# A change to a kernel

A Trainium2 kernel in raw Bass. Each change is traced through the code before it is run; then its result is given, and at the end why.

## The inputs

From the reference program:

~~~python
D_MODEL = 1024
BATCH = 1
SEQ = 256
DEPTH = 1
GRID_W = 64
MEM_LEN = 256
MEM_HEADS = 4
MEM_HEAD_DIM = 128
HEAD_DIM = 64
NA_HEADS = 8
NA_WIN_ROWS = 8
NA_WIN_COLS = 16
DIL_GROUPS = ((128, 1), (512, 4), (2048, 16))
DIL_HEADS_PER_GROUP = 4
DIL_HEADS = DIL_HEADS_PER_GROUP * len(DIL_GROUPS)
DIL_BLOCK = 128
T5_BUCKETS = 32
T5_MAX_DIST = 1024
N_EXPERTS = 32
TOP_K = 4
D_FF = D_MODEL
SWIGLU_ALPHA = 1.702
SWIGLU_LIMIT = 7.0
MOE_BLOCK = 128
RMS_EPS = 1e-6
NEG_INF = -1e30
N_BRANCH = 3
WIDTH_A = NA_HEADS * HEAD_DIM
WIDTH_B = DIL_HEADS * HEAD_DIM
WIDTH_B_OUT = DIL_HEADS_PER_GROUP * HEAD_DIM
WIDTH_C = MEM_HEADS * MEM_HEAD_DIM
IN_COLS = 3 * WIDTH_A + 3 * WIDTH_B + WIDTH_C + N_BRANCH * D_MODEL
kernel_name = "hybrid_gated_na_dilated_mem_moe_encoder"
_drawn_inputs = setup_inputs
def setup_inputs(seed: int = 0) -> dict:
    key = jax.random.key(seed)
    ks = jax.random.split(key, 24)
    f32 = jnp.float32
    nrm = lambda k, shape, s: jax.random.normal(k, shape, f32) * s
    L = DEPTH
    return {
        "x": nrm(ks[0], (BATCH, SEQ, D_MODEL), 1.0),
        "mem": nrm(ks[1], (BATCH, MEM_LEN, D_MODEL), 1.0),
        "attn_norm_g": 1.0 + nrm(ks[2], (L, D_MODEL), 0.02),
        "mem_norm_g": 1.0 + nrm(ks[3], (L, D_MODEL), 0.02),
        "w_in": nrm(ks[4], (L, D_MODEL, IN_COLS), D_MODEL ** -0.5),
        "w_mem_kv": nrm(ks[5], (L, D_MODEL, 2 * WIDTH_C), D_MODEL ** -0.5),
        "na_rpb": nrm(ks[6], (L, NA_HEADS, 2 * NA_WIN_ROWS - 1, 2 * NA_WIN_COLS - 1), 0.2),
        "t5_rel_bias": nrm(ks[7], (T5_BUCKETS, DIL_HEADS), 0.2),
        "w_branch_a": nrm(ks[8], (L, WIDTH_A, D_MODEL), WIDTH_A ** -0.5),
        "w_branch_b": nrm(ks[9], (L, WIDTH_B_OUT, D_MODEL), WIDTH_B_OUT ** -0.5),
        "w_branch_c": nrm(ks[10], (L, WIDTH_C, D_MODEL), WIDTH_C ** -0.5),
        "w_out": nrm(ks[11], (L, D_MODEL, D_MODEL), D_MODEL ** -0.5),
        "ffn_norm_g": 1.0 + nrm(ks[12], (L, D_MODEL), 0.02),
        "router_w": nrm(ks[13], (L, D_MODEL, N_EXPERTS), D_MODEL ** -0.5),
        "router_b": nrm(ks[14], (L, N_EXPERTS), 0.01),
        "expert_w_gate_up": nrm(ks[15], (L, N_EXPERTS, D_MODEL, 2 * D_FF), D_MODEL ** -0.5),
        "expert_b_gate_up": nrm(ks[16], (L, N_EXPERTS, 2 * D_FF), 0.02),
        "expert_w_down": nrm(ks[17], (L, N_EXPERTS, D_FF, D_MODEL), D_FF ** -0.5),
        "expert_b_down": nrm(ks[18], (L, N_EXPERTS, D_MODEL), 0.02),
        "final_norm_g": 1.0 + nrm(ks[19], (D_MODEL,), 0.02),
    }
def setup_inputs(seed=0):
    import zlib
    import numpy as np
    out = dict(_drawn_inputs(seed))
    spreads = {}
    factors = {'mem_norm_g': 5.021,
     'expert_b_gate_up': 5.124,
     'expert_b_down': 5.932,
     'final_norm_g': 8.055,
     'na_rpb': 2.867,
     't5_rel_bias': 6.426,
     'router_b': 3.416}
    for name, (base, spread) in spreads.items():
        noise = np.random.default_rng([zlib.crc32(name.encode()), seed]).standard_normal(out[name].shape)
        drawn = base * np.exp(spread * noise) if base else spread * noise
        out[name] = __import__('jax').numpy.asarray(drawn.astype(out[name].dtype))
    for name, factor in factors.items():
        out[name] = (out[name] * factor).astype(out[name].dtype)
    return out
~~~

## The kernel

This version passes the check below. Parts that the changes do not touch are left out, as marked.

~~~python
import math
from contextlib import ExitStack
import numpy as np
import concourse.bass as bass
from concourse import mybir
F32 = mybir.dt.float32
F32R = mybir.dt.float32r
I32 = mybir.dt.int32
ALU = mybir.AluOpType
ACT = mybir.ActivationFunctionType
AX_X = mybir.AxisListType.X
P = 128
D = 1024
KC = D // P
S = 256
T = S // P
MEM = 256
GRID_W, WIN_COLS, WIN_ROWS = 64, 16, 8
NA_HEADS, HD = 8, 64
DIL = (1, 4, 16)
DIL_WINDOW = (128, 512, 2048)
GROUP_HEADS = 4
DIL_HEADS = GROUP_HEADS * len(DIL)
MEM_HEADS, MEM_HD = 4, 128
T5_BUCKETS, T5_MAX_DIST = 32, 1024
EXPERTS, TOP_K = 32, 4
ALPHA, LIMIT, EPS = 1.702, 7.0, 1e-6
NEG = -1e30
SENTINEL = -3e38
REPLACED = -3.2e38
NO_SLOT = 4096.0
BLK = 64
CHUNK = 2048
RING = 20
ARENA = 47600
MEM_V_SLOT, SCORE_SLOT, GATE_SLOT, QK_SLOT = 7, 8, 10, 17
FRONT_SLOT, FRONT_RING = 12, 4
HIGH_SLOTS = (11, 16)
LATE = {40: 1, 41: 0}
IMAGES = 3
EXPERT_CHUNKS = 12
MAX_OVERFLOW = S * TOP_K // BLK
REL = 2 * S
IMG = 2 * P + 2
SLOTS_W = 256
FRONT = ([("mem", i) for i in range(4)] + [("in", i) for i in (15, 16)] + [("in", i) for i in range(15)]
# ... lines 47 to 50 left out
NF = len(FRONT)
OUT0 = NF - 4
assert tuple(LATE) == (NF - 2, NF - 1)
LAST_A, ONLY_B = FRONT.index(("branch_a", 1)), FRONT.index(("branch_b", 0))
WIDE = (("mem", 2), ("in", 4), ("in", 12), ("in", 17), ("in", 19), ("in", 25))
WIDE_FIRST = [i for i, chunk in enumerate(FRONT) if chunk in WIDE]
WIDE_LAST = [i + 1 for i in WIDE_FIRST]
assert all(FRONT[i + 1] == (FRONT[i][0], FRONT[i][1] + 1) for i in WIDE_FIRST)
PLAIN = [sum(not kind.startswith("branch") for kind, _ in FRONT[:i]) for i in range(NF + 1)]
MERGE_BANK = (6, 7, 2, 3)
OUT_BANK = ((PLAIN[OUT0] % 2, (PLAIN[OUT0] + 1) % 2), (6, 7))
UNITS = [("C", 0, 0), ("C", 1, 0)] + [("A", j, 0) for j in range(4)] + [("B", j, g) for j in range(2) for g in range(3)]
NU = len(UNITS)
OUTPUT_OF = [0, 1, 2, 3, 4, 5, 6, 6, 6, 7, 7, 7]
LAST_OF_B = (8, 11)
SCALE_AT = {2: 0, 3: 1, 4: 2, 5: 3, 6: 4, 7: 5, 8: 6, 11: 7}
TURN_LAG, PV_LAG = 3, 4
WARM = 18
STEP_AFTER = {6: 0, 7: 1, 10: 2, 11: 3, 12: 4, 13: 5, 18: 6, 19: 7, 20: 8, 22: 9, 23: 10, 24: 11, 27: 12, 28: 13, 29: 14,
              30: 15}
T5_STORE_AFTER = 11
STEP_SLOT = {s: i for i, s in STEP_AFTER.items()}
DOWN_BIAS_AT = {10: (0, 0), 11: (0, 1), 12: (1, 0), 13: (1, 1)}
IMAGE_AFTER = {u: 9 if u < 2 + IMAGES else STEP_SLOT[u - IMAGES] + FRONT_RING for u in range(2, NU)}
EARLY_AFTER = {8: (0,), 12: (2,), 16: (4,), 20: (6,), 34: (8,), 36: (7,), 38: (17,)}
FIRST_LAP = {12: 38, 10: 39, 14: 40, 16: 40, 18: 40, 19: NF}
FIRST_LONG = 4
LENT_TO = 6
LENT = tuple(EXPERT_CHUNKS * LENT_TO + j for j in (1, 2, 3))
QK_DONE, QKV_DONE = {"C": 6, "A": 10, "B": 18}, {"C": 6, "A": 12, "B": 21}
QKT = {0: 8, 1: 10, 2: 12, 3: 14, 6: 16, 7: 18, 8: 20, 9: 22, 10: 0, 11: 2, 15: 4, 16: 6}
V_COL = {4: 0, 5: 256, 12: 512, 13: 768, 14: 1024}
Q_SCALE = {0: HD ** -0.5, 1: HD ** -0.5, 6: HD ** -0.5, 7: HD ** -0.5, 8: HD ** -0.5,
           15: MEM_HD ** -0.5, 16: MEM_HD ** -0.5}
GATE_BRANCH = {**{i: (1, i - 17) for i in range(17, 21)}, **{i: (0, i - 25) for i in range(25, 29)},
               **{i: (1, i - 21) for i in range(21, 25)}}
def own_parity(u):
    kind, _, g = UNITS[u]
    return kind == "B" and g > 0
def image_rows(u):
    kind, j, g = UNITS[u]
    return 2 * j if kind == "A" else NA_HEADS + g * GROUP_HEADS + 2 * j
def unit_blocks(u):
    kind, j, g = UNITS[u]
    if kind == "A":
        return 8 + j, 12 + j, 128 * j
    b = g * 2 + j
    return 16 + b, (22 + b) % 24, 512 + 128 * b
PART_PAIRS = ((0, 0), (1, 0), (0, 1))
def output_blocks(o):
    kind, j, _ = UNITS[last_unit_of(o)]
    return {"C": (4 + 2 * j, 2), "A": (8 + j, 1), "B": (j, 1)}[kind]
def gate_up_chunk(n):
    return EXPERT_CHUNKS * n - 4 if n else 0
def down_chunk(n):
    return gate_up_chunk(n + 1) + KC if n + 1 < EXPERTS else EXPERT_CHUNKS * EXPERTS - 4
def transfers():
    short, long, down = [(j, 2) for j in range(0, KC, 2)], [(0, 4), (4, 4)], [(KC, 2), (KC + 2, 2)]
    end_down = [(KC, 2), (KC + 2, 1), (KC + 3, 1)]
    first_down = [(KC + j, 1) for j in range(4)]
    order = [(0, 0, 2), (0, 2, 2), (0, 4, 2), (0, 6, 1), (0, 7, 1)]
    for n in range(1, EXPERTS):
        lent = [(0, 4), (4, 1), (5, 1), (6, 1), (7, 1)]
        order += [(n, *t) for t in (lent if n == LENT_TO else long if FIRST_LONG <= n < EXPERTS - 1 else short)]
        order += [(n - 1, *t) for t in (first_down if n == 1 else down if n < EXPERTS - 1 else end_down)]
    order += [(EXPERTS - 1, *t) for t in end_down]
    c, out = 0, {}
    for e, j, m in order:
        out[c] = (e, j, m)
        c += m
    return out
TRANSFERS = transfers()
def last_unit_of(o):
    return max(u for u in range(NU) if OUTPUT_OF[u] == o)
def build(nc, t):
# ... lines 126 to 133 left out
    t5_scratch = nc.dram_tensor("t5_scratch", [DIL_HEADS, REL], F32, kind="Internal").ap()
    with ExitStack() as ctx:
        def sb(name, shape, dt=F32):
            return ctx.enter_context(nc.sbuf_tensor(name, shape, dt))
        def sem(name):
            return ctx.enter_context(nc.semaphore(name))
        ident = sb("ident", [P, P])
# ... lines 141 to 149 left out
        earlier, ones = until_ranked[:, 256:256 + P], until_ranked[:, 256 + P:512]
# ... lines 151 to 154 left out
        rstd = sb("rstd", [P, 4, T])
# ... lines 156 to 161 left out
        def split_at(name, at, *dims):
            return nc.alloc_sbuf_tensor_at(name, [P, *dims], F32R, offset=base + 4 * at)
        def area(off, *dims):
            n = int(np.prod(dims))
            assert off + n <= ARENA
            flat = arena[:, off:off + n]
            if len(dims) == 2:
                return flat.rearrange("p (a b) -> p a b", a=dims[0])
            if len(dims) == 3:
                return flat.rearrange("p (a b c) -> p a b c", a=dims[0], b=dims[1])
            if len(dims) == 4:
                return flat.rearrange("p (a b c d) -> p a b c d", a=dims[0], b=dims[1], c=dims[2])
            return flat
# ... lines 175 to 203 left out
        def raw_of(i):
            if i in LATE:
                return late_raw[:, LATE[i], :]
            return ring[:, FRONT_SLOT + i % FRONT_RING, :]
        def high_of(i):
            return late_high[:, LATE[i], :] if i in LATE else w_high[i % 2][:]
        def low_of(i):
            return late_low[:, LATE[i], :] if i in LATE else w_low[i % FRONT_RING][:]
        def gate_cols(buf, lo, width):
            if buf:
                return gates[:, :, lo:lo + width]
            half = v[:, :, 0:512] if lo >= 512 else mv
            return half[:, :, lo % 512:lo % 512 + width]
        XT = nc.alloc_sbuf_tensor_at("gathered_T", [P, 2, KC, 2 * BLK], F32, offset=h_at)
# ... lines 218 to 220 left out
        def moe(*dims):
            at = place[0]
            place[0] += int(np.prod(dims))
            return area(at, *dims)
        x1T = xn[:].rearrange("p t c -> p (t c)").rearrange("p (k s) -> p k s", k=KC)
        P_pair, PW = moe(T, 2 * BLK), moe(T, 2 * BLK)
        WT = moe(2, S)
# ... lines 228 to 230 left out
        sig = moe(512)
# ... lines 232 to 248 left out
        final_g, far_iota, b_dn = x[:, 0, :], x[:, 1, :], x[0:EXPERTS, 1, :]
        final = xn[:]
        ps = ctx.enter_context(nc.psum_tensor("ps", [P, 8, 512], F32))
# ... lines 252 to 262 left out
        out_saved = sem("out_saved")
# ... lines 264 to 290 left out
        PW_ready, WT_ps, WT_ready = sem("PW_ready"), sem("WT_ps"), sem("WT_ready")
        gate_ready, gu_drained, sig_ready = sem("gate_ready"), sem("gu_drained"), sem("sig_ready")
        prod_ready, act_ready = sem("prod_ready"), sem("act_ready")
        aT_ps, aT_ready, y_ready = sem("aT_ps"), sem("aT_ready"), sem("y_ready")
        sums_done = sem("sums_done")
        final_ready, half_squares, half_mean = sem("final_ready"), sem("half_squares"), sem("half_mean")
        dve_chain = sem("dve_chain")
        eps_ready = sem("eps_ready")
        block = ctx.enter_context(nc.Block())
        def front_landed(eng, i):
            if i in LATE:
                eng.wait_ge(late_in[i], 16)
            else:
                eng.wait_ge(landed[FRONT_SLOT + i % FRONT_RING], 16 * (i // FRONT_RING + 1))
        def ring_slot(c):
            return c % RING
        def front_fills(r):
            return len(range(r - FRONT_SLOT, NF - len(LATE), FRONT_RING)) if FRONT_SLOT <= r < FRONT_SLOT + FRONT_RING else 0
        x_flat = x[:].rearrange("p t c -> p (t c)")
        bias_flat = bias_raw[:].rearrange("p b c -> p (b c)")
        lent_pieces = {LENT[2]: [behind_work[:, 512 * i:512 * (i + 1)] for i in range(4)],
                       LENT[0]: [bias_flat[:, 0:512], bias_flat[:, 512:1024], until_ranked[:], until_routed],
                       LENT[1]: [x_flat[:, 512 * i:512 * (i + 1)] for i in range(4)]}
        def piece(c, i):
            return lent_pieces[c][i] if c in LENT else ring[:, ring_slot(c), 512 * i:512 * (i + 1)]
        def fills_through(c):
            return front_fills(ring_slot(c)) + sum(ring_slot(b) == ring_slot(c) for b in TRANSFERS if b <= c and b not in LENT)
        ALL_CHUNKS = EXPERTS * EXPERT_CHUNKS
        def overflow_fills(j):
            return front_fills(ring_slot(j)) + sum(ring_slot(c) == ring_slot(j) for c in TRANSFERS if c not in LENT) + 1
        def by_row(dst, tt):
            return dst[:, tt, :].rearrange("p (a q) -> p a q", a=KC)
        def rows_of(src, tt):
            return src[:, tt, :].rearrange("p (q a) -> p a q", a=KC)
        def bcast(ap, axis, n):
            dims = [list(d) for d in ap.ap]
            return bass.AP(ap.tensor, ap.offset, dims[:axis] + [[0, n]] + dims[axis:])
        def reversed_tiles(ap):
            dims = [list(d) for d in ap.ap]
            step, n = dims[-1]
            return bass.AP(ap.tensor, ap.offset + (P - 1) * step, dims[:-1] + [[P * step, n // P], [-step, P]])
        def output_parts(o):
            b, n = output_blocks(o)
            src = ps[:, 4 + o % 2, 0:n * S]
            if UNITS[last_unit_of(o)][0] == "C":
                return qkP[:, b:b + 2, :], mkP[:, b - 4:b - 2, :], src.rearrange("p (h q) -> p h q", h=2)
            low = b + (4 if b >= 8 else 2)
            return (qkP[:, b, :].rearrange("p (t q) -> p t q", t=T), qkP[:, low, :].rearrange("p (t q) -> p t q", t=T),
                    reversed_tiles(src))
        @block.sync
        def _(sp):
            def load_weights(e, j, m, r):
                if j < KC:
                    src = w_gu[bass.ds(e, 1), :, j * CHUNK:(j + m) * CHUNK].rearrange("o p c -> (o p) c")
                else:
                    first = (j - KC) % 2 * CHUNK
                    src = w_dn[bass.ds(e, 1), :, (j - KC) // 2, first:first + m * CHUNK].rearrange("o p c -> (o p) c")
                sp.dma_start(ring[:, r:r + m, :].rearrange("p r c -> p (r c)"), src).then_inc(landed[r], 16)
            def lend(c, first, n, place):
                e, j, _ = TRANSFERS[c]
                src = w_gu[bass.ds(e, 1), :, j * CHUNK + 512 * first:j * CHUNK + 512 * (first + n)].rearrange("o p c -> (o p) c")
                sp.dma_start(place, src).then_inc(lent_in[c], 16)
            for tt in range(T):
                sp.dma_start(mem_raw[:, tt, :], t["mem"].rearrange("b (t p) d -> (b p) t d", p=P)[:, tt, :]).then_inc(mem_in[tt], 16)
            sp.dma_start(ident[:], t["ident"]).then_inc(first_in, 16)
            sp.dma_start(g_rows[:], t["g_rows"]).then_inc(first_in, 16)
            for i in range(NF):
# ... lines 358 to 415 left out
            def load_bias():
                for part in range(2):
                    for h in range(2):
                        row = EXPERTS * (2 * part + h)
                        sp.dma_start(bias_raw[row:row + EXPERTS], b_gu[0].rearrange("e (b h c) -> h e b c", b=2, h=2)[h]
                                     ).then_inc(bias_in, 16)
            sp.wait_ge(merged_ready, 4)
            sp.dma_start(iota, bass.AP(t["iota"].tensor, 0, [[0, P], [1, BLK]])).then_inc(iota_in, 16)
            for c, used in FIRST_LAP.items():
                if used == NF:
# ... lines 426 to 436 left out
            for c, (_, _, m) in TRANSFERS.items():
# ... lines 438 to 444 left out
                if c == gate_up_chunk(LENT_TO + 2):
                    assert c - RING + m > LENT[1]
                    sp.dma_start(b_dn, t["expert_b_down"].rearrange("l e c -> (l e) c")).then_inc(b_dn_in, 16)
                    sp.dma_start(final_g, bass.AP(t["final_norm_g"].tensor, 0, [[0, P], [1, D]])).then_inc(final_g_in, 16)
            sp.wait_ge(routed, 1)
            n_over = sp.value_load(ovf[0:1, MAX_OVERFLOW:MAX_OVERFLOW + 1], min_val=0, max_val=MAX_OVERFLOW)
            with sp.If(0 < n_over):
                sp.dma_start(far_iota, bass.AP(t["iota"].tensor, 0, [[0, P], [1, D]])).then_inc(iota_in, 16)
                with sp.Fori(0, MAX_OVERFLOW) as b:
                    with sp.If(b < n_over):
                        e_b = sp.value_load(ovf[0:1, bass.ds(b, 1)], min_val=0, max_val=EXPERTS - 1)
                        sp.wait_ge(chunk_used, b * EXPERT_CHUNKS + (NF + ALL_CHUNKS))
                        for j in range(0, EXPERT_CHUNKS, 2):
                            load_weights(e_b, j, 2, ring_slot(j))
            for tt in range(T):
                sp.wait_ge(final_ready, 2 * tt + 2)
                sp.dma_start(t["out"].rearrange("b (p t) d -> (b p) t d", p=P)[:, tt, :], final[:, tt, :]).then_inc(out_saved, 16)
            sp.wait_ge(out_saved, 32)
        @block.gpsimd
        def _(pool):
            for i in range(NF):
                if i:
                    front_landed(pool, i)
                for h in range(2):
                    half = slice(h * CHUNK // 2, (h + 1) * CHUNK // 2)
                    pool.wait_ge(high_ready, 2 * i + h + 1 if i else 2)
                    last = nc.gpsimd.tensor_tensor(low_of(i)[:, half], raw_of(i)[:, half],
                                                   high_of(i)[:, half].bitcast(F32), ALU.subtract)
                last.then_inc(low_ready, 1)
            pool.wait_ge(rstd_ready, 1)
            pool.wait_ge(parts_ps, 1)
            nc.gpsimd.tensor_scalar(by_row(xn, 0), rows_of(x, 0), rstd[:, 2, 0:1], None, ALU.mult).then_inc(normed, 1)
        @block.tensor
        def _(pe):
            def mm(out, lhsT, rhs, start, stop, **kw):
                return nc.tensor.matmul(out, lhsT, rhs, start=start, stop=stop, **kw)
            def turn(src, m, first_bank):
                pe.wait_ge(normed, m + 1)
                for k in range(KC):
                    for tt in range(T):
                        last = nc.tensor.transpose(ps[:, first_bank + k // 2, (k % 2) * S + tt * P:(k % 2) * S + (tt + 1) * P],
                                                   src[:, tt, k * P:(k + 1) * P], ident[:])
                    if k % 2:
                        last.then_inc(turned, 1)
# ... lines 489 to 491 left out
            pe.wait_ge(first_in, 32)
            nc.tensor.transpose(ps[:, 3, 0:4 * KC], g_rows[:], ident[0:4 * KC, 0:4 * KC]).then_inc(gcols_ps, 1)
            turn(mem_n, 0, 4)
            def head_scores(u):
# ... lines 496 to 564 left out
            def turn_x1(ks, tt, evacuated, at):
                pe.wait_ge(front_evac, PLAIN[OUT0] + evacuated)
                for n, k in enumerate(ks):
                    bank, col = at(n)
                    last = nc.tensor.transpose(ps[:, bank, col:col + P], x[:, tt, k * P:(k + 1) * P], ident[:])
                return last
            def router_part(s):
                pe.wait_ge(x1T_dve if s % 2 else x1T_act, s // 2 + 1)
                for k in range(2):
                    last = mm(ps[32 * s:32 * s + EXPERTS, OUT_BANK[0][1], 0:S], rw[:, 2 * s + k, :], x1T[:, 2 * s + k, :], k == 0, k == 1)
                return last
            def parts_of_chunk(i, a, k, kc):
                if a == 0 and k % (kc // 2) == 0:
                    pe.wait_ge(high_ready, 2 * i + 1 + k // (kc // 2))
                if a == 2 and k == 0:
                    pe.wait_ge(low_ready, i + 1)
            def turn_merged(q):
                pe.wait_ge(merged_ready, q + 1)
                for k in range(2):
                    for tt in range(T):
                        last = nc.tensor.transpose(ps[:, MERGE_BANK[q], k * S + tt * P:k * S + (tt + 1) * P],
                                                   xn[:, tt, (2 * q + k) * P:(2 * q + k + 1) * P], ident[:])
                last.then_inc(turned, 1)
# ... lines 588 to 712 left out
            def open_with_x(tt, hn):
                return mm(ps[:, 4 + 2 * tt + hn, :], ident[:], x[:, tt, 512 * hn:512 * (hn + 1)], True, False, skip_group_check=True)
            def open_half_with_x(half):
                cols = slice(256 * half, 256 * half + 256)
                mm(ps[:, 7, cols], ident[:], x[:, 1, 512 + 256 * half:768 + 256 * half], half == 0, False, skip_group_check=True)
# ... lines 718 to 732 left out
            open_with_x(1, 0).then_inc(sums_open, 1)
            def gather_half(half, width, bank=3):
                for k in range(4):
                    for tt in range(T):
                        last = mm(ps[:, bank, k * P:k * P + width], xn[:, tt, (4 * half + k) * P:(4 * half + k + 1) * P],
                                  P_pair[:, tt, 0:width], tt == 0, tt == T - 1)
                last.then_inc(gathered, 1)
            def scatter(wt_slot, by_bank=None):
                for tt in range(T):
                    for hn in range(2):
                        if by_bank and tt + hn:
                            last.then_inc(by_bank, 1)
                        last = mm(ps[:, 4 + 2 * tt + hn, :], WT[64 * hn:64 * hn + 64, wt_slot, tt * P:(tt + 1) * P],
                                  y_sb[64 * hn:64 * hn + 64, :], False, False, skip_group_check=True)
                if by_bank:
                    last.then_inc(by_bank, 1)
            def bias_rows(pick_slot, first=True):
                for b in range(2):
                    mm(ps[:, b, :], pick[:, pick_slot, :], bias_parts[:, b, :], first, False, skip_group_check=True)
            def gate_up(weights, k, xt, first=False):
                for b in range(2):
                    for h in range(2):
                        last = mm(ps[64 * h:64 * h + 64, b, :], xt[:, k, :],
                                  weights(2 * b + h), first, k == KC - 1,
                                  skip_group_check=True)
                last.then_inc(chunk_used, 1)
            def turn_weights():
                for tt in range(T):
                    last = nc.tensor.transpose(ps[:, 3, tt * P:(tt + 1) * P], PW[:, tt, :], ident[:])
                last.then_inc(WT_ps, 1)
            def turn_act():
                for f in range(4):
                    last = nc.tensor.transpose(ps[:, 2, f * P:(f + 1) * P], sig.rearrange("p (q f) -> p f q", f=4)[:, f, :], ident[:])
                last.then_inc(aT_ps, 1)
            def down(slot, j, bank):
                for kk in range(2):
                    k = 2 * (j - KC) + kk
                    for hn in range(2):
                        last = mm(ps[64 * hn:64 * hn + 64, bank, :], aT[:, k % 4, BLK * (k // 4):BLK * (k // 4) + BLK],
                                  ring[:, slot, kk * D + 512 * hn:kk * D + 512 * (hn + 1)],
                                  k == 0, k == KC - 1)
                last.then_inc(chunk_used, 1)
# ... lines 775 to 778 left out
            def add_down_bias(tt, hn):
                pe.wait_ge(b_dn_in, 16)
                mm(ps[:, 4 + 2 * tt + hn, :], wT_sel[:, tt * P:(tt + 1) * P], b_dn[:, 512 * hn:512 * (hn + 1)],
                   False, False, skip_group_check=True)
# ... lines 783 to 787 left out
            def weights_landed(c):
                if c in LENT:
                    pe.wait_ge(lent_in[c], {LENT[0]: 48, LENT[1]: 16, LENT[2]: 16}[c])
                else:
                    pe.wait_ge(landed[ring_slot(c)], 16 * fills_through(c))
            def down_products(n, bank):
                pe.wait_ge(aT_ready, n + 1)
                for j in range(KC, EXPERT_CHUNKS):
                    c = down_chunk(n) + j - KC
                    if c in TRANSFERS:
                        weights_landed(c)
                    down(ring_slot(c), j, bank)
            for n in range(EXPERTS):
                xt = XT[:, n // 2 % 2, :, BLK * (n % 2):BLK * (n % 2) + BLK]
                if n:
                    pe.wait_ge(gu_drained, n + 1)
                    pe.wait_ge(pick_ready, n + 1)
                    bias_rows(n % 2)
# ... lines 806 to 810 left out
                for k in range(KC):
# ... lines 812 to 817 left out
                    if k == 3:
# ... lines 819 to 825 left out
                        if n >= 2:
                            pe.wait_ge(y_ready, n - 1)
                            scatter((n - 2) % 2)
                        if n in DOWN_BIAS_AT:
                            add_down_bias(*DOWN_BIAS_AT[n])
                        if n >= 1:
                            pe.wait_ge(PW_ready, n)
                            turn_weights()
                    if k == 5 and n + 2 < EXPERTS:
                        pe.wait_ge(P_ready, n // 2 + 2)
                        if n >= 1:
                            pe.wait_ge(WT_ready, n)
                        gather_half(n % 2, 2 * BLK)
                if n >= 1:
                    if n + 2 < EXPERTS:
                        pe.wait_ge(XT_ready, n + 3)
                    else:
                        pe.wait_ge(WT_ready, n)
                    down_products(n - 1, 3)
                    pe.wait_ge(act_ready, n + 1)
                    turn_act()
            def close_second_last():
                pe.wait_ge(y_ready, EXPERTS - 1)
                scatter((EXPERTS - 2) % 2)
                pe.wait_ge(PW_ready, EXPERTS)
                turn_weights()
            close_second_last()
            pe.wait_ge(gu_drained, EXPERTS + 1)
            down_products(EXPERTS - 1, 0)
            pe.wait_ge(WT_ready, EXPERTS)
            pe.wait_ge(y_ready, EXPERTS)
            scatter(1, sums_done)
            n_over = pe.value_load(ovf[0:1, MAX_OVERFLOW:MAX_OVERFLOW + 1], min_val=0, max_val=MAX_OVERFLOW)
            with pe.If(0 < n_over):
                with pe.Fori(0, MAX_OVERFLOW) as b:
                    with pe.If(b < n_over):
# ... lines 862 to 867 left out
                        pe.wait_ge(pick_ready, b + (EXPERTS + 1))
                        pe.wait_ge(gu_drained, n + 1)
                        bias_rows(1)
                        for k in range(KC):
# ... lines 872 to 874 left out
                            if k == 3:
                                pe.wait_ge(PW_ready, n + 1)
                                turn_weights()
                        pe.wait_ge(WT_ready, n + 1)
                        pe.wait_ge(act_ready, n + 1)
                        turn_act()
                        pe.wait_ge(aT_ready, n + 1)
                        for j in range(KC, EXPERT_CHUNKS):
                            if j % 2 == 0:
                                pe.wait_ge(landed[ring_slot(j)], (b + overflow_fills(j)) * 16)
                            down(ring_slot(j), j, 3)
                        pe.wait_ge(y_ready, n + 1)
                        scatter(1, overflow_added)
        @block.scalar
        def _(act):
            def square_sums(src, junk, m, arrive=None):
                for tt in range(T):
                    if arrive:
                        act.wait_ge(arrive[tt], 16)
                    last = nc.scalar.activation(junk[:, tt, :], src[:, tt, :], ACT.Square, accum_out=sumsq[:, m, tt:tt + 1])
                last.then_inc(sq_done, 1)
                act.wait_ge(sq_done, m + 1)
                nc.scalar.activation(rstd[:, m, :], sumsq[:, m, :], ACT.Sqrt, scale=1.0 / D, bias=eps[:, 0:1]
                                     ).then_inc(std_ready, 1)
            def high_of_turned(parts, turn_no, gain, banks, first=0):
                for q, bank in enumerate(banks, first):
                    act.wait_ge(turned, 4 * turn_no + q + 1)
                    for k in (2 * q, 2 * q + 1):
                        last = nc.scalar.mul(parts[:, 0, k, :], ps[:, bank, (k % 2) * S:(k % 2 + 1) * S],
                                             g_cols[:, gain * KC + k:gain * KC + k + 1])
                    last.then_inc(h_high, 1)
            def high_of_merged(q):
                act.wait_ge(turned, 8 + q + 1)
                nc.scalar.copy(mergedHL[:, q // 2, 0, 2 * (q % 2):2 * (q % 2) + 2, :],
                               ps[:, MERGE_BANK[q], :].rearrange("p (k t) -> p k t", k=2)).then_inc(h_high, 1)
            def high_part(i):
                front_landed(act, i)
                if i >= 2:
                    act.wait_ge(chunk_used, i - 1)
                for h in range(2):
                    half = slice(h * CHUNK // 2, (h + 1) * CHUNK // 2)
                    nc.scalar.copy(high_of(i)[:, half], raw_of(i)[:, half]).then_inc(high_ready, 1)
# ... lines 917 to 925 left out
            def exps(u):
                kind, j, g = UNITS[u]
                o = OUTPUT_OF[u]
                act.wait_ge(max_ready, o + 1)
                for hh in range(2):
                    for tt in range(T):
                        p = scores[:, u % 4, hh, tt, 0:P if own_parity(u) else S]
                        last = nc.scalar.activation(p, p, ACT.Exp, bias=neg_max[:, o, 2 * hh + tt:2 * hh + tt + 1],
                                                    accum_out=exp_sum[:, u, 2 * hh + tt:2 * hh + tt + 1])
                last.then_inc(exp_done, 1)
            def divide(u):
                o = OUTPUT_OF[u]
                act.wait_ge(inverse_ready, o + 1)
                for hh in range(2):
                    for tt in range(T):
                        p = scores[:, u % 4, hh, tt, 0:P if own_parity(u) else S]
                        last = nc.scalar.mul(p, p, inv_sum[:, o, 2 * hh + tt:2 * hh + tt + 1])
                last.then_inc(divided, 1)
            def move_wide(i, tt):
                kind, n = FRONT[i - 1]
                src = ps[:, (PLAIN[i - 1] + tt) % 2, :]
                if kind == "mem":
                    e = nc.scalar.copy(mv[:, tt, :], src)
                elif n in V_COL:
                    e = nc.scalar.copy(v[:, tt, V_COL[n]:V_COL[n] + 512], src)
                else:
                    buf, c = GATE_BRANCH[n]
                    act.wait_ge(t5_saved, 16)
                    e = nc.scalar.activation(gate_cols(buf, c * 256, 512)[:, tt, :], src, ACT.Sigmoid)
                e.then_inc(front_evac, 1)
            for i, (kind, n) in enumerate(FRONT):
# ... lines 957 to 1002 left out
                if i in STEP_AFTER:
                    s = STEP_AFTER[i]
                    u = s - TURN_LAG
                    if 0 <= u < NU:
# ... lines 1007 to 1009 left out
                        k = 1 if own_parity(u) else T
                        nc.scalar.copy(pT[:, u % 2, 1, 0:k], ps[:, 7, 0:k * S].rearrange("p (k q) -> p k q", k=k)).then_inc(pT_act, 1)
                    if s < NU and s == last_unit_of(OUTPUT_OF[s]):
                        for w in range(NU):
# ... lines 1014 to 1016 left out
                    if 0 <= u < NU and u == last_unit_of(OUTPUT_OF[u]):
                        o = OUTPUT_OF[u]
                        act.wait_ge(pv_done, u + 1)
                        high, _, src = output_parts(o)
                        nc.scalar.copy(high, src).then_inc(out_high, 1)
            def squares(tt, half, evacuated):
                act.wait_ge(front_evac, PLAIN[OUT0] + evacuated)
                if tt or half:
                    act.wait_ge(square_parts, 2 * half + tt)
                nc.scalar.activation(ps[:, OUT_BANK[0][0], :], x[:, tt, 512 * half:512 * half + 512], ACT.Square,
                                     accum_out=part_sums[:, tt, half:half + 1]).then_inc(square_parts, 1)
            squares(0, 0, 1)
            squares(1, 0, 2)
            act.wait_ge(x1_turned, 1)
            nc.scalar.copy(x1T[:, 0:2, :], ps[:, 2, :].rearrange("p (k t) -> p k t", k=2)).then_inc(x1T_act, 1)
            squares(0, 1, 3)
            act.wait_ge(x1_turned, 2)
            nc.scalar.copy(x1T[:, 4:8, 0:P], ps[:, 4, :].rearrange("p (k t) -> p k t", k=4))
            act.wait_ge(x1_turned, 3)
            nc.scalar.copy(x1T[:, 4:6, P:2 * P], ps[:, 5, 0:2 * P].rearrange("p (k t) -> p k t", k=2)).then_inc(x1T_act, 1)
            squares(1, 1, 5)
            act.wait_ge(sums_ready, 1)
            nc.scalar.activation(rstd[:, 2, :], sumsq[:, 2, :], ACT.Sqrt, scale=1.0 / D, bias=eps[:, 0:1]).then_inc(std_ready, 1)
            act.wait_ge(rstd_ready, 1)
            act.wait_ge(parts_ps, 1)
            nc.scalar.mul(by_row(xn, 1), rows_of(x, 1), rstd[:, 2, 1:2]).then_inc(tile_normed, 1)
            act.wait_ge(top_ready, 1)
            for tt in range(T):
                last = nc.scalar.activation(prob[:, tt, :], logits[:, tt, 0:EXPERTS], ACT.Exp, bias=neg_top[:, tt:tt + 1])
            last.then_inc(probs_exp, 1)
            act.wait_ge(bias_in, 64)
            nc.scalar.copy(bias_parts[:], bias_raw[:]).then_inc(bias_high, 1)
            def move_gathered(half, xt, width, count_before, bank=3):
                act.wait_ge(gathered, count_before + 1)
                for k in range(4):
                    c = 4 * half + k
                    last = nc.scalar.mul(xt[:, c, 0:width], ps[:, bank, k * P:k * P + width],
                                         g_cols[:, 3 * KC + c:3 * KC + c + 1])
                last.then_inc(XT_ready, 1)
            for half in range(2):
                move_gathered(half, XT[:, 0], 2 * BLK, half, 3 - half)
            def move_weights(n, wt_slot):
                act.wait_ge(WT_ps, n + 2)
                nc.scalar.copy(WT[:, wt_slot, :], ps[:, 3, 0:S]).then_inc(WT_ready, 1)
            def sigmoid(n):
                act.wait_ge(gate_ready, n + 1)
                nc.scalar.activation(sig, gate_c, ACT.Sigmoid, scale=ALPHA).then_inc(sig_ready, 1)
            def move_down(chunks, bank, n):
                act.wait_ge(chunk_used, chunks + NF)
                act.wait_ge(prod_ready, n + 1)
                act.wait_ge(sig_ready, n + 1)
                nc.scalar.copy(y_sb, ps[:, bank, :]).then_inc(y_ready, 1)
            for n in range(EXPERTS):
                if n:
                    move_weights(n - 1, (n - 1) % 2)
                if n + 2 < EXPERTS:
                    move_gathered(n % 2, XT[:, (n // 2 + 1) % 2], 2 * BLK, n + 2)
                sigmoid(n)
                if n:
                    move_down(down_chunk(n - 1) + 4, 3, n)
            move_weights(EXPERTS - 1, (EXPERTS - 1) % 2)
            n_over = act.value_load(ovf[0:1, MAX_OVERFLOW:MAX_OVERFLOW + 1], min_val=0, max_val=MAX_OVERFLOW)
            with act.If(0 < n_over):
                with act.Fori(0, MAX_OVERFLOW) as b:
                    with act.If(b < n_over):
                        for half in range(2):
                            move_gathered(half, XT[:, 0], BLK, b * 2 + (EXPERTS + half))
# ... lines 1084 to 1087 left out
                        nc.scalar.copy(b_tmp[:, 1, 0:1], eps[:])
            nc.scalar.activation(b_tmp[:, 0, 0:1], eps[:], ACT.Sqrt)
            for tt in range(T):
                for h in range(2):
                    cols = slice(512 * h, 512 * h + 512)
                    act.wait_ge(sums_done, 2 * tt + h + 1)
                    last = nc.scalar.activation(final[:, tt, cols], ps[:, 4 + 2 * tt + h, :], ACT.Square,
                                                accum_out=part_sums[:, tt, h:h + 1])
                    last.then_inc(half_squares, 1)
                act.wait_ge(half_squares, 2 * tt + 2)
                act.wait_ge(half_mean, tt + 1)
                nc.scalar.activation(rstd[:, 3, tt:tt + 1], part_sums[:, tt, 1:2], ACT.Sqrt, scale=1.0 / D,
                                     bias=sumsq[:, 3, tt:tt + 1]).then_inc(std_ready, 1)
        @block.vector
        def _(dve):
            vec = nc.vector
            links = [0]
            def link(i):
                links[0] += 1
                i.then_inc(dve_chain, 1)
                dve.wait_ge(dve_chain, links[0])
            def normalise(src, dst, m):
                dve.wait_ge(std_ready, m + 1)
                link(vec.reciprocal(rstd[:, m, :], rstd[:, m, :]))
                for tt in range(T):
                    last = vec.tensor_scalar(dst[:, tt, :], src[:, tt, :], rstd[:, m, tt:tt + 1], None, ALU.mult)
                last.then_inc(normed, 1)
            def low_of_turned(parts, turn_no, gain, banks, first=0):
                for q, bank in enumerate(banks, first):
                    dve.wait_ge(h_high, 4 * turn_no + q + 1)
                    high = parts[:, 0, 2 * q:2 * q + 2, :].bitcast(F32)
                    src = ps[:, bank, :].rearrange("p (k t) -> p k t", k=2)
                    for k in range(2):
                        c = gain * KC + 2 * q + k
                        last = vec.scalar_tensor_tensor(parts[:, 1, 2 * q + k, :], src[:, k, :], g_cols[:, c:c + 1],
                                                        high[:, k, :], ALU.mult, ALU.subtract)
                    last.then_inc(h_low, 1)
            def low_of_merged(q):
                dve.wait_ge(h_high, 8 + q + 1)
                ks = slice(2 * (q % 2), 2 * (q % 2) + 2)
                vec.tensor_tensor(mergedHL[:, q // 2, 1, ks, :], ps[:, MERGE_BANK[q], :].rearrange("p (k t) -> p k t", k=2),
                                  mergedHL[:, q // 2, 0, ks, :].bitcast(F32), ALU.subtract).then_inc(h_low, 1)
            def merge(y, gate_buf, lo, width, add):
                m, g = xn[:, :, lo:lo + width], gate_cols(gate_buf, lo, width)
                if not add:
                    return vec.tensor_tensor(m, g, y, ALU.mult)
                link(vec.tensor_tensor(g, g, y, ALU.mult))
                return vec.tensor_tensor(m, m, g, ALU.add)
# ... lines 1136 to 1284 left out
            def gather_matrix(col, width, slots):
                for tt in range(T):
                    last = vec.tensor_scalar(P_pair[:, tt, col:col + width], slots, keys_at[0][:, tt, keys_at[1]], None,
                                             ALU.is_equal)
                return last
# ... lines 1290 to 1317 left out
            def pick_rows(pick_slot, e):
                vec.tensor_copy(pick[:, pick_slot, :].rearrange("p (h s) -> p h s", h=2),
                                bcast(pick_raw[:, :, e].rearrange("p h o -> p (h o)"), 2, BLK)).then_inc(pick_ready, 1)
            def expert(n, key_tile, slots, e, chunks, pick_next=None):
                dve.wait_ge(WT_ps, n + 1)
                for tt in range(T):
                    last = vec.tensor_scalar(PW[:, tt, :].rearrange("p (a s) -> p a s", a=2), bcast(slots, 1, 2),
                                             key_tile[:, tt, e], w_sel[:, tt, e], ALU.is_equal, ALU.mult)
                last.then_inc(PW_ready, 1)
                if pick_next is not None:
                    pick_rows(pick_next, slice(n + 1, n + 2))
                dve.wait_ge(chunk_used, chunks)
                vec.tensor_scalar(gate_c, ps[:, 0, :], LIMIT, None, ALU.min).then_inc(gate_ready, 1)
                vec.tensor_scalar(up_c, ps[:, 1, :], -LIMIT, LIMIT, ALU.max, ALU.min).then_inc(gu_drained, 1)
                dve.wait_ge(gate_ready, n + 1)
                dve.wait_ge(gu_drained, n + 2)
                vec.scalar_tensor_tensor(up_c, up_c, 1.0, gate_c, ALU.add, ALU.mult).then_inc(prod_ready, 1)
                dve.wait_ge(prod_ready, n + 1)
                dve.wait_ge(sig_ready, n + 1)
                vec.tensor_tensor(sig, up_c, sig, ALU.mult).then_inc(act_ready, 1)
                dve.wait_ge(aT_ps, n + 1)
                vec.tensor_copy(aT, ps[:, 2, :].rearrange("p (f s) -> p f s", f=4)).then_inc(aT_ready, 1)
# ... lines 1340 to 1348 left out
            dve.wait_ge(chunk_used, ALL_CHUNKS + NF)
            vec.tensor_copy(y_sb, ps[:, 0, :]).then_inc(y_ready, 1)
            dve.wait_ge(routed, 1)
            n_over = dve.value_load(ovf[0:1, MAX_OVERFLOW:MAX_OVERFLOW + 1], min_val=0, max_val=MAX_OVERFLOW)
# ... lines 1353 to 1363 left out
                               b * EXPERT_CHUNKS + (NF + ALL_CHUNKS + KC))
            dve.wait_ge(final_g_in, 16)
            def first_half_mean(tt):
                dve.wait_ge(half_squares, 2 * tt + 1)
                vec.tensor_scalar(sumsq[:, 3, tt:tt + 1], part_sums[:, tt, 0:1], 1.0 / D, EPS, ALU.mult, ALU.add
                                  ).then_inc(half_mean, 1)
            first_half_mean(0)
            for tt in range(T):
                dve.wait_ge(std_ready, 3 + tt + 1)
                link(vec.reciprocal(rstd[:, 3, tt:tt + 1], rstd[:, 3, tt:tt + 1]))
                for h, cols in enumerate((slice(0, 512), slice(512, D))):
                    if tt == 0 and h:
                        first_half_mean(1)
                    vec.scalar_tensor_tensor(final[:, tt, cols], ps[:, 4 + 2 * tt + h, :], rstd[:, 3, tt:tt + 1], final_g[:, cols],
                                             ALU.mult, ALU.mult).then_inc(final_ready, 1)
def t5_bucket(rel):
    half = T5_BUCKETS // 2
    exact = half // 2
    n = np.abs(rel)
    large = exact + (np.log(np.maximum(n, 1).astype(np.float32) / exact) / math.log(T5_MAX_DIST / exact)
                     * (half - exact)).astype(np.int32)
    return np.where(rel > 0, half, 0) + np.where(n < exact, n, np.minimum(large, half - 1))
def constants():
# ... lines 1387 to 1404 left out
    return {"pick": pick.reshape(P, 2, EXPERTS + 1), "bucket_onehot": onehot, "group_of_head": group, "na_mask": na_mask, "ident": np.eye(P, dtype=np.float32),
            "stack4": np.tile(np.eye(EXPERTS, dtype=np.float32), (4, 1)),
            "earlier": np.triu(np.ones((P, P), np.float32), 1), "iota": np.arange(D, dtype=np.float32)}
_DIRECT = ["x", "mem", "w_in", "w_mem_kv", "t5_rel_bias", "w_branch_a", "w_branch_b", "w_branch_c", "w_out", "router_w",
           "router_b", "expert_w_gate_up", "expert_b_gate_up", "expert_w_down", "expert_b_down", "final_norm_g"]
def kernel(**inputs):
# ... lines 1411 to 1424 left out
    t = {n: nc.dram_tensor(f"in_{n}", a.shape, mybir.dt.from_np(a.dtype), kind="ExternalInput").ap()
         for n, a in arrays.items()}
    t["out"] = nc.dram_tensor("out_0", (1, S, D), F32, kind="ExternalOutput").ap()
# ... lines 1428 to 1431 left out
~~~

## The check

Each version is built for the chip and then run in the instruction-level simulator with its race detector on. The run must end, and the outputs must be finite and agree with the reference within bounds. A version can fail by a data race, a semaphore race, a deadlock, NaN or inf, wrong values, a read of memory that it has not written, or a refusal by the build. The simulator fills memory that was never written with NaN and refuses most reads of bytes that still belong to an earlier tile. The race detector takes semaphore waits and drains, with what follows from them, as order. Queue order serves between TensorE's matmuls and transposes, except in the row-tile case below; on another engine it does not order a compute instruction's write after an earlier compute instruction's read, whatever the distance. It also counts as data races, when nothing orders them, two engines on one PSUM bank and 32-partition quadrant, reads included; two matmuls from different row tiles of one tiling mode into one bank and quadrant; and two Pool instructions in which different Q7 cores both read or both write the same 16 partitions, the cores being counted from each operand's start partition. A wait on an engine's compute instruction covers its earlier compute instructions. Most reads of SBUF or PSUM bytes last written under another tensor's name are refused, padding included.

## Change 1, to the kernel above

~~~diff
--- before.py
+++ after.py
@@ -106,14 +106,13 @@
     return gate_up_chunk(n + 1) + KC if n + 1 < EXPERTS else EXPERT_CHUNKS * EXPERTS - 4
 def transfers():
     short, long, down = [(j, 2) for j in range(0, KC, 2)], [(0, 4), (4, 4)], [(KC, 2), (KC + 2, 2)]
-    end_down = [(KC, 2), (KC + 2, 1), (KC + 3, 1)]
-    first_down = [(KC + j, 1) for j in range(4)]
+    down_singly = [(KC + j, 1) for j in range(4)]
     order = [(0, 0, 2), (0, 2, 2), (0, 4, 2), (0, 6, 1), (0, 7, 1)]
     for n in range(1, EXPERTS):
         lent = [(0, 4), (4, 1), (5, 1), (6, 1), (7, 1)]
         order += [(n, *t) for t in (lent if n == LENT_TO else long if FIRST_LONG <= n < EXPERTS - 1 else short)]
-        order += [(n - 1, *t) for t in (first_down if n == 1 else down if n < EXPERTS - 1 else end_down)]
-    order += [(EXPERTS - 1, *t) for t in end_down]
+        order += [(n - 1, *t) for t in (down_singly if n == 1 else down if n < EXPERTS - 1 else down_singly)]
+    order += [(EXPERTS - 1, *t) for t in down_singly]
     c, out = 0, {}
     for e, j, m in order:
         out[c] = (e, j, m)
@@ -294,6 +293,7 @@
         aT_ps, aT_ready, y_ready = sem("aT_ps"), sem("aT_ready"), sem("y_ready")
         sums_done = sem("sums_done")
         final_ready, half_squares, half_mean = sem("final_ready"), sem("half_squares"), sem("half_mean")
+        rstd_final, gained, act_scaled = sem("rstd_final"), sem("gained"), sem("act_scaled")
         dve_chain = sem("dve_chain")
         eps_ready = sem("eps_ready")
         block = ctx.enter_context(nc.Block())
@@ -313,6 +313,7 @@
                        LENT[1]: [x_flat[:, 512 * i:512 * (i + 1)] for i in range(4)]}
         def piece(c, i):
             return lent_pieces[c][i] if c in LENT else ring[:, ring_slot(c), 512 * i:512 * (i + 1)]
+        LAST_WEIGHTS_BANK = 1
         def fills_through(c):
             return front_fills(ring_slot(c)) + sum(ring_slot(b) == ring_slot(c) for b in TRANSFERS if b <= c and b not in LENT)
         ALL_CHUNKS = EXPERTS * EXPERT_CHUNKS
@@ -456,10 +457,12 @@
                         sp.wait_ge(chunk_used, b * EXPERT_CHUNKS + (NF + ALL_CHUNKS))
                         for j in range(0, EXPERT_CHUNKS, 2):
                             load_weights(e_b, j, 2, ring_slot(j))
-            for tt in range(T):
-                sp.wait_ge(final_ready, 2 * tt + 2)
-                sp.dma_start(t["out"].rearrange("b (p t) d -> (b p) t d", p=P)[:, tt, :], final[:, tt, :]).then_inc(out_saved, 16)
-            sp.wait_ge(out_saved, 32)
+            out_rows = t["out"].rearrange("b (p t) d -> (b p) t d", p=P)
+            sp.wait_ge(final_ready, 2)
+            sp.dma_start(out_rows[:, 0, :], final[:, 0, :]).then_inc(out_saved, 16)
+            sp.wait_ge(final_ready, 3)
+            sp.dma_start(out_rows[:, 1, 0:512], final[:, 1, 0:512]).then_inc(out_saved, 16)
+            sp.wait_ge(out_saved, 48)
         @block.gpsimd
         def _(pool):
             for i in range(NF):
@@ -756,9 +759,9 @@
                                   weights(2 * b + h), first, k == KC - 1,
                                   skip_group_check=True)
                 last.then_inc(chunk_used, 1)
-            def turn_weights():
+            def turn_weights(bank=3):
                 for tt in range(T):
-                    last = nc.tensor.transpose(ps[:, 3, tt * P:(tt + 1) * P], PW[:, tt, :], ident[:])
+                    last = nc.tensor.transpose(ps[:, bank, tt * P:(tt + 1) * P], PW[:, tt, :], ident[:])
                 last.then_inc(WT_ps, 1)
             def turn_act():
                 for f in range(4):
@@ -793,6 +796,13 @@
             def down_products(n, bank):
                 pe.wait_ge(aT_ready, n + 1)
                 for j in range(KC, EXPERT_CHUNKS):
+                    if n == EXPERTS - 2 and j == KC + 2:
+                        pe.wait_ge(gu_drained, EXPERTS + 1)
+                        pe.wait_ge(PW_ready, EXPERTS)
+                        turn_weights(LAST_WEIGHTS_BANK)
+                    if n == EXPERTS - 1 and j == KC + 1:
+                        pe.wait_ge(y_ready, EXPERTS - 1)
+                        scatter((EXPERTS - 2) % 2)
                     c = down_chunk(n) + j - KC
                     if c in TRANSFERS:
                         weights_landed(c)
@@ -844,13 +854,6 @@
                     down_products(n - 1, 3)
                     pe.wait_ge(act_ready, n + 1)
                     turn_act()
-            def close_second_last():
-                pe.wait_ge(y_ready, EXPERTS - 1)
-                scatter((EXPERTS - 2) % 2)
-                pe.wait_ge(PW_ready, EXPERTS)
-                turn_weights()
-            close_second_last()
-            pe.wait_ge(gu_drained, EXPERTS + 1)
             down_products(EXPERTS - 1, 0)
             pe.wait_ge(WT_ready, EXPERTS)
             pe.wait_ge(y_ready, EXPERTS)
@@ -1055,9 +1058,9 @@
                 last.then_inc(XT_ready, 1)
             for half in range(2):
                 move_gathered(half, XT[:, 0], 2 * BLK, half, 3 - half)
-            def move_weights(n, wt_slot):
+            def move_weights(n, wt_slot, bank=3):
                 act.wait_ge(WT_ps, n + 2)
-                nc.scalar.copy(WT[:, wt_slot, :], ps[:, 3, 0:S]).then_inc(WT_ready, 1)
+                nc.scalar.copy(WT[:, wt_slot, :], ps[:, bank, 0:S]).then_inc(WT_ready, 1)
             def sigmoid(n):
                 act.wait_ge(gate_ready, n + 1)
                 nc.scalar.activation(sig, gate_c, ACT.Sigmoid, scale=ALPHA).then_inc(sig_ready, 1)
@@ -1072,9 +1075,10 @@
                 if n + 2 < EXPERTS:
                     move_gathered(n % 2, XT[:, (n // 2 + 1) % 2], 2 * BLK, n + 2)
                 sigmoid(n)
+                if n == EXPERTS - 1:
+                    move_weights(EXPERTS - 1, (EXPERTS - 1) % 2, LAST_WEIGHTS_BANK)
                 if n:
                     move_down(down_chunk(n - 1) + 4, 3, n)
-            move_weights(EXPERTS - 1, (EXPERTS - 1) % 2)
             n_over = act.value_load(ovf[0:1, MAX_OVERFLOW:MAX_OVERFLOW + 1], min_val=0, max_val=MAX_OVERFLOW)
             with act.If(0 < n_over):
                 with act.Fori(0, MAX_OVERFLOW) as b:
@@ -1091,13 +1095,20 @@
                 for h in range(2):
                     cols = slice(512 * h, 512 * h + 512)
                     act.wait_ge(sums_done, 2 * tt + h + 1)
-                    last = nc.scalar.activation(final[:, tt, cols], ps[:, 4 + 2 * tt + h, :], ACT.Square,
+                    if tt and h:
+                        act.wait_ge(gained, 1)
+                    last = nc.scalar.activation(sig if tt and h else final[:, tt, cols], ps[:, 4 + 2 * tt + h, :], ACT.Square,
                                                 accum_out=part_sums[:, tt, h:h + 1])
                     last.then_inc(half_squares, 1)
                 act.wait_ge(half_squares, 2 * tt + 2)
                 act.wait_ge(half_mean, tt + 1)
                 nc.scalar.activation(rstd[:, 3, tt:tt + 1], part_sums[:, tt, 1:2], ACT.Sqrt, scale=1.0 / D,
                                      bias=sumsq[:, 3, tt:tt + 1]).then_inc(std_ready, 1)
+            act.wait_ge(rstd_final, 2)
+            act.wait_ge(gained, 1)
+            nc.scalar.mul(final[:, 1, 512:D], final[:, 1, 512:D], rstd[:, 3, 1:2]).then_inc(act_scaled, 1)
+            act.wait_ge(act_scaled, 1)
+            act.dma_start(t["out"].rearrange("b (p t) d -> (b p) t d", p=P)[:, 1, 512:D], final[:, 1, 512:D]).then_inc(out_saved, 16)
         @block.vector
         def _(dve):
             vec = nc.vector
@@ -1368,12 +1379,16 @@
                 vec.tensor_scalar(sumsq[:, 3, tt:tt + 1], part_sums[:, tt, 0:1], 1.0 / D, EPS, ALU.mult, ALU.add
                                   ).then_inc(half_mean, 1)
             first_half_mean(0)
+            dve.wait_ge(sums_done, 4)
+            vec.tensor_tensor(final[:, 1, 512:D], ps[:, 7, :], final_g[:, 512:D], ALU.mult).then_inc(gained, 1)
             for tt in range(T):
                 dve.wait_ge(std_ready, 3 + tt + 1)
-                link(vec.reciprocal(rstd[:, 3, tt:tt + 1], rstd[:, 3, tt:tt + 1]))
-                for h, cols in enumerate((slice(0, 512), slice(512, D))):
-                    if tt == 0 and h:
+                vec.reciprocal(rstd[:, 3, tt:tt + 1], rstd[:, 3, tt:tt + 1]).then_inc(rstd_final, 1)
+                dve.wait_ge(rstd_final, tt + 1)
+                for h in range(2 - tt):
+                    if h:
                         first_half_mean(1)
+                    cols = slice(512 * h, 512 * h + 512)
                     vec.scalar_tensor_tensor(final[:, tt, cols], ps[:, 4 + 2 * tt + h, :], rstd[:, 3, tt:tt + 1], final_g[:, cols],
                                              ALU.mult, ALU.mult).then_inc(final_ready, 1)
 def t5_bucket(rel):
~~~

### Trace

1. Hunks in order.
 - `transfers()`: the down chunks of experts 30 and 31 become four single transfers. Touches `TRANSFERS`, `landed[r]`, `fills_through`, `overflow_fills`.
 - New semaphores `rstd_final`, `gained`, `act_scaled`; new constant `LAST_WEIGHTS_BANK = 1`.
 - SP output: tile 0 whole, then the first half of tile 1; final wait `out_saved` 48.
 - `turn_weights(bank=3)` and `move_weights(..., bank=3)` take a bank.
 - `down_products`: expert 31's weight turn goes into the products of expert 30; the scatter of 30 goes into the products of 31. `close_second_last` and the later `gu_drained` wait are removed.
 - ACT calls `move_weights(31, 1, 1)` before the last `move_down`.
 - Final norm: `sig` is the junk output for tile 1 half 1; DVE writes `final[:, 1, 512:D]` from bank 7; ACT scales it and stores it.
 - DVE final loop: `rstd_final` replaces `link`, and tile 1 has one half.

2. Do the single transfers keep the counts? `down_chunk(30)` = 12*31-4+8 = 376 and `down_chunk(31)` = 380. Expert 30 had starts 376, 378, 379 (slots 16, 18, 19) and gains 377 (slot 17). Expert 31 had 380, 382, 383 (slots 0, 2, 3) and gains 381 (slot 1). `down_products` tests `if c in TRANSFERS` and waits `16 * fills_through(c)`, which counts starts from the same table. Overflow uses only even j from 0 to 10, so the odd starts leave `overflow_fills` alone. The SP lines that bound each transfer by `chunk_used` are left out; a transfer of m=1 was already used there for experts 30 and 31.

3. Can PE pass the new waits inside the products of expert 30? At n=30, j=10 it waits `gu_drained` 33 and `PW_ready` 32. `expert(31)` supplies both: it tests `gu_drained` against n+2 = 33 after its own increment, and its PW increment is the 32nd. It first waits `WT_ps` 32. `move_weights(n)` waits n+2, so one increment precedes the experts; the turns in iterations 1..31 bring 32, the last at k==3 of iteration 31, before `down_products(30, 3)`. It then waits for expert 31's gate-up chunks, also issued earlier. Before that DVE finished `expert(30)`, whose `aT_ready` 31 PE has already taken. No cycle forms.

4. Is bank 1 free for the turn? Its readers are DVE's `up_c` from `ps[:, 1, :]`, which carries `.then_inc(gu_drained, 1)`; value 33 covers that and the earlier read of bank 0. PE's own gate-up matmuls into banks 0 and 1 precede in queue order. The transpose writes columns 0..255, and ACT copies `ps[:, bank, 0:S]` after `WT_ps` 33. A later PE write to bank 1 exists only in overflow, after `pe.wait_ge(WT_ready, EXPERTS)`. Bank 1 closes.

5. ACT order in iteration 31: `move_weights(30, 0)` needs `WT_ps` 32; `sigmoid(31)` needs `gate_ready` 32; `move_weights(31, 1, 1)` needs 33, which PE gives at j=10; `move_down` needs the end of expert 30's products. `sigmoid` stands before the wait, and the turn itself needs only DVE, so nothing circles. WT slot 1 held expert 29; its scatter ran at k==3 of iteration 31, before the turn, so `WT_ps` 33 orders the overwrite.

6. The removed block had waits `y_ready` 31, `PW_ready` 32 and `gu_drained` 33. The last two are in step 4's place, ahead of `down_products(31, 0)`, so bank 0 is drained before its reuse. `y_ready` 31 now stands at n=31, j=9. Could the 32nd increment, from DVE, meet that wait? DVE waits `chunk_used` `ALL_CHUNKS + NF`, which needs j=11 of the same products, after PE passed the wait. The same count orders DVE's overwrite of `y_sb` after the scatter of 30 and after ACT's write. Expert 30's WT is in slot 0, untouched by the move to slot 1.

7. Does a scatter amid the products of 31 disturb an accumulation group? The products use bank 0 with 64-partition outputs; the scatter uses banks 4..7. Its row halves keep separate banks: hn=0 writes 4 and 6, hn=1 writes 5 and 7. The turn amid the products of 30 writes bank 1 while the group is in bank 3. The Trainium skill's PSUM page states that `first_mm` clears bits only in the bank written, so the open partial sums stay.

8. Bank 7 at the end: can DVE and ACT meet there? DVE waits `sums_done` 4, then reads bank 7 into `final[:, 1, 512:D]`, incrementing `gained`. ACT reads banks 4, 5, 6, then `if tt and h: act.wait_ge(gained, 1)` before bank 7. DVE's scaled reads come after `std_ready` 4 (banks 4, 5) and 5 (bank 6), each after ACT's square there. With overflow, would `sums_done` alone be too early? `first_half_mean(0)` stands ahead and waits `half_squares` 1, an ACT increment after ACT's overflow loop; the tail of that loop is left out, and the earlier final squares depended on the same order.

9. Trip through the end waits. ACT squares tile 0: `half_squares` 1, 2. DVE gives `half_mean` 1, then `gained`. ACT gives `std_ready` 4 and squares tile 1 half 0: `half_squares` 3. DVE takes the reciprocal, `rstd_final` 1, writes half 0, runs `first_half_mean(1)` on count 3, writes half 1: `final_ready` 2. ACT does half 1 after `gained`, takes `half_mean` 2 and gives `std_ready` 5. DVE gives `rstd_final` 2 and, since `range(2 - tt)` is one trip, `final_ready` 3. SP's waits 2 and 3 are met exactly. The in-place reciprocal is waited on before its use on DVE and by ACT.

10. New operands. `tensor_tensor` has one PSUM and one SBUF input, legal for DVE; `final_g` is covered by `final_g_in` 16. `sig` is [P, 512], written by ACT before in `sigmoid`; its last reader is PE's `turn_act`, which `sums_done` orders. `final` is `xn[:]`; its PE readers precede `sums_done` in PE order. ACT no longer writes junk into `final[:, 1, 512:D]`, so DVE's early product survives. The in-place `mul` waits for `gained` and `rstd_final` 2.

11. The ACT store waits `act_scaled` 1, so the data has landed in SBUF. The DMA page allows plain DMAs from ACT. Its columns 512..1023 do not meet SP's 0..511. `out_saved` gets 16 from each of three DMAs on two queues; the page warns that partial counts on a shared semaphore identify no transfer. The only wait is 48, the full total, so no subset meets it. Values are unchanged apart from rounding: sum times gain, then times rstd.

12. Weighing: no fault is found. The riskiest new access is the turn into bank 1 during expert 30's products, closed by `pe.wait_ge(gu_drained, EXPERTS + 1)`; next is DVE's early read of bank 7, closed by `act.wait_ge(gained, 1)`. What remains uncertain is the unprinted transfer loop and overflow tail. The forecast is that the version should pass.

Verdict before the run: it passes the check (chance of passing: 88 in 100).

### Result

The version passed the check. It also gave the right result on a Trainium2 chip.

## Why change 1 passed

A near version failed with a data race:

~~~text
PsumBankConflict: PSUM bank conflict (core 0): DVE READ(ps) and the earlier Activation READ(ps) both use PSUM bank 5, partitions 0-31, and nothing orders them: the earlier instruction is Activation instruction #497 and engine DVE is only synchronized with Activation instructions through #496.
Prior Instruction I-6653 : ACT Activation wait:S[sums_done]>=2 out=[dt.float32@x_normed_set+512:[[2048, 128], [1, 512]], dt.float32@arena_49_set+45423:[[47600, 128], [1, 1]]] in=[dt.float32@ps_set+2560:[[4096, 128], [1, 512]], 0, 1, 0] func=ActivationFunctionType.Square  update:S[half_squares]++1
[cut]
~~~

From that version to this one (the hunks that bear on the fault; 4 others are left out):

~~~diff
--- before.py
+++ after.py
@@ -1100,5 +1096,7 @@
                     cols = slice(512 * h, 512 * h + 512)
                     act.wait_ge(sums_done, 2 * tt + h + 1)
-                    last = nc.scalar.activation(final[:, tt, cols], ps[:, 4 + 2 * tt + h, :], ACT.Square,
+                    if tt and h:
+                        act.wait_ge(gained, 1)
+                    last = nc.scalar.activation(sig if tt and h else final[:, tt, cols], ps[:, 4 + 2 * tt + h, :], ACT.Square,
                                                 accum_out=part_sums[:, tt, h:h + 1])
                     last.then_inc(half_squares, 1)
@@ -1381,20 +1379,17 @@
                 vec.tensor_scalar(sumsq[:, 3, tt:tt + 1], part_sums[:, tt, 0:1], 1.0 / D, EPS, ALU.mult, ALU.add
                                   ).then_inc(half_mean, 1)
-            def apply_gain(tt, h):
-                cols = slice(512 * h, 512 * h + 512)
-                dve.wait_ge(half_squares, 2 * tt + h)
-                dve.wait_ge(sums_done, 2 * tt + h + 1)
-                vec.tensor_tensor(final[:, tt, cols], ps[:, 4 + 2 * tt + h, :], final_g[:, cols], ALU.mult).then_inc(gained, 1)
             first_half_mean(0)
-            apply_gain(0, 1)
-            apply_gain(1, 1)
+            dve.wait_ge(sums_done, 4)
+            vec.tensor_tensor(final[:, 1, 512:D], ps[:, 7, :], final_g[:, 512:D], ALU.mult).then_inc(gained, 1)
             for tt in range(T):
-                if tt:
-                    first_half_mean(tt)
                 dve.wait_ge(std_ready, 3 + tt + 1)
                 vec.reciprocal(rstd[:, 3, tt:tt + 1], rstd[:, 3, tt:tt + 1]).then_inc(rstd_final, 1)
                 dve.wait_ge(rstd_final, tt + 1)
-                vec.scalar_tensor_tensor(final[:, tt, 0:512], ps[:, 4 + 2 * tt, :], rstd[:, 3, tt:tt + 1], final_g[:, 0:512],
-                                         ALU.mult, ALU.mult).then_inc(final_ready, 1)
+                for h in range(2 - tt):
+                    if h:
+                        first_half_mean(1)
+                    cols = slice(512 * h, 512 * h + 512)
+                    vec.scalar_tensor_tensor(final[:, tt, cols], ps[:, 4 + 2 * tt + h, :], rstd[:, 3, tt:tt + 1], final_g[:, cols],
+                                             ALU.mult, ALU.mult).then_inc(final_ready, 1)
 def t5_bucket(rel):
     half = T5_BUCKETS // 2
~~~

The likeliest break is the early DVE read of PSUM next to ACT's squares. DVE now does it once, on bank 7 after `sums_done` 4, and increments `gained`. ACT's square of bank 7 stands behind `if tt and h:` / `act.wait_ge(gained, 1)`, so the two reads are ordered.

The near version shows what this prevents. `apply_gain(0, 1)` reads bank 4+0+1 = 5 after `dve.wait_ge(half_squares, 2 * tt + h)`, which is 1, and `sums_done` 2. The ACT instruction in the message also waits `sums_done` >= 2, reads bank 5 (`ps_set+2560`, 5 times 512) and raises `half_squares` to 2. Value 1 therefore covers only the previous square, as "only synchronized with Activation instructions through #496" says. `apply_gain(1, 1)` has the same off-by-one: value 3, while bank 7's square is the fourth.

The deciding rule is that two engines may not read one bank and quadrant unordered. It comes from the message, and the Trainium skill's PSUM page measured the same on trn2, reads included. DVE's reads of banks 4 and 5 now wait for `std_ready` 4, and bank 6 for 5. `sig if tt and h else final[:, tt, cols]` also keeps ACT's junk off DVE's early product.

The trace in hindsight. Step 8 decided it. Step 10 is false where overflow runs: "its last reader is PE's turn_act, which `sums_done` orders". `scatter(1, sums_done)` stands before the overflow loop, whose printed `turn_act()` comes later. ACT's `gained` wait is likely the cover, since DVE raises it after its own overflow code. The same step's "`final` is `xn[:]`; its PE readers precede `sums_done` in PE order" fails there too: ACT's overflow `move_gathered` waits for further gathers.

The transfer bounds in step 2 and the overflow tail in step 8 rested on left-out lines. The pass settles the first in the simulator; whether overflow ran is not shown.

To carry over. When a second engine starts reading a PSUM bank that another engine also reads, count the semaphore value that the other engine's read of that same bank produces, and check that the wait asks for at least that value, that a wait on a later compute instruction of that engine, or on what follows from it, covers the read, or that the other read waits in turn.
